# A change to a kernel

A Trainium2 kernel in raw Bass. Each change is traced through the code before it is run; then its result is given, and at the end why.

## The inputs

From the reference program:

~~~python
D_MODEL = 1024
BATCH = 1
SEQ = 512
DEPTH = 2
N_META = 16
BLOCK = 128
WINDOW = 128
ROPE_THETA = 10000.0
EPS = 1e-6
NEG = -1e30
SWA_HEADS = 8
SWA_KV_HEADS = 2
SWA_HEAD_DIM = 64
SWA_GROUP = SWA_HEADS // SWA_KV_HEADS
MLA_HEADS = 8
MLA_Q_RANK = 256
MLA_KV_RANK = 128
MLA_NOPE_DIM = 64
MLA_ROPE_DIM = 32
MLA_V_DIM = 64
MLA_QK_DIM = MLA_NOPE_DIM + MLA_ROPE_DIM
SWA_Q_W = SWA_HEADS * SWA_HEAD_DIM
SWA_KV_W = SWA_KV_HEADS * SWA_HEAD_DIM
MLA_OUT_W = MLA_HEADS * MLA_V_DIM
MIX_W = SWA_Q_W + MLA_OUT_W
IN_W = SWA_Q_W + 2 * SWA_KV_W + MLA_Q_RANK + MLA_KV_RANK + MLA_ROPE_DIM
D_FF = -(-8 * D_MODEL // (3 * 256)) * 256
kernel_name = "hymba_swa_sink_mla_hybrid"
_drawn_inputs = setup_inputs
def setup_inputs(seed: int = 0) -> dict:
    key = jax.random.key(seed)
    ks = jax.random.split(key, 20)
    f32 = jnp.float32
    nrm = lambda k, shape, scale: jax.random.normal(k, shape, f32) * scale
    gain = lambda k, shape: 1.0 + 0.02 * jax.random.normal(k, shape, f32)
    return {
        "x": nrm(ks[0], (BATCH, SEQ, D_MODEL), 1.0),
        "meta_tokens": nrm(ks[1], (N_META, D_MODEL), 1.0),
        "attn_norm": gain(ks[2], (DEPTH, D_MODEL)),
        "w_in": nrm(ks[3], (DEPTH, D_MODEL, IN_W), D_MODEL ** -0.5),
        "q_norm": gain(ks[4], (DEPTH, MLA_Q_RANK)),
        "w_q_up": nrm(ks[5], (DEPTH, MLA_Q_RANK, MLA_HEADS * MLA_QK_DIM), MLA_Q_RANK ** -0.5),
        "kv_norm": gain(ks[6], (DEPTH, MLA_KV_RANK)),
        "w_kv_up": nrm(ks[7], (DEPTH, MLA_KV_RANK, MLA_HEADS * (MLA_NOPE_DIM + MLA_V_DIM)),
                        MLA_KV_RANK ** -0.5),
        "sinks": nrm(ks[8], (DEPTH, SWA_HEADS), 1.0),
        "out_norm_swa": gain(ks[9], (DEPTH, SWA_Q_W)),
        "out_norm_mla": gain(ks[10], (DEPTH, MLA_OUT_W)),
        "w_o": nrm(ks[11], (DEPTH, MIX_W, D_MODEL), MIX_W ** -0.5),
        "ffn_norm": gain(ks[12], (DEPTH, D_MODEL)),
        "w_gate": nrm(ks[13], (DEPTH, D_MODEL, D_FF), D_MODEL ** -0.5),
        "w_up": nrm(ks[14], (DEPTH, D_MODEL, D_FF), D_MODEL ** -0.5),
        "w_down": nrm(ks[15], (DEPTH, D_FF, D_MODEL), D_FF ** -0.5),
        "final_norm": gain(ks[16], (D_MODEL,)),
    }
def setup_inputs(seed=0):
    import zlib
    import numpy as np
    out = dict(_drawn_inputs(seed))
    spreads = {}
    factors = {'q_norm': 5.653,
     'kv_norm': 2.779,
     'sinks': 3.827,
     'out_norm_swa': 3.731,
     'out_norm_mla': 3.743,
     'ffn_norm': 4.056,
     'final_norm': 2.84}
    for name, (base, spread) in spreads.items():
        noise = np.random.default_rng([zlib.crc32(name.encode()), seed]).standard_normal(out[name].shape)
        drawn = base * np.exp(spread * noise) if base else spread * noise
        out[name] = __import__('jax').numpy.asarray(drawn.astype(out[name].dtype))
    for name, factor in factors.items():
        out[name] = (out[name] * factor).astype(out[name].dtype)
    return out
~~~

## The kernel

This version passes the check below. Parts that the changes do not touch are left out, as marked.

~~~python
from contextlib import ExitStack
import numpy as np
import concourse.bass as bass
from concourse import mybir
F32 = mybir.dt.float32
F32R = mybir.dt.float32r
ALU = mybir.AluOpType
ACT = mybir.ActivationFunctionType
AX = mybir.AxisListType
P = 128
D_MODEL = 1024
DEPTH = 2
N_META = 16
SEQ = 512
T = N_META + SEQ
NB = SEQ // P
EPS = 1e-6
NEG = -1e30
HEADS = 8
SWA_DIM = 64
Q_RANK = 256
KV_RANK = 128
NOPE = 64
ROPE = 32
V_DIM = 64
SWA_SCALE = SWA_DIM ** -0.5
MLA_SCALE = (NOPE + ROPE) ** -0.5
D_FF = -(-8 * D_MODEL // (3 * 256)) * 256
KT = D_MODEL // P
FT = D_FF // P
UNIT = KT * P
CHUNK = T // 2
U_IN, U_KV, U_Q, U_O, U_GU, U_DOWN = 0, 10, 11, 13, 21, 21 + 2 * FT
DOWN_PARTS = (6, 6, 5, 5)
DOWN_AT = (0, 6, 12, 17)
UNITS = U_DOWN + KT * len(DOWN_PARTS)
RAW, SPLIT = 4, 2
O_UNITS = [(0, 0), (2, 0), (0, 1), (2, 1), (4, 0), (6, 0), (4, 1), (6, 1)]
S_RING, PT_BANK, O_BANK = 4, 5, 7
S_LONG = 512 - (T - P)
STAT_AT, ROOT_AT, MIX_AT = 42, 47, 49
PROJ = ["kva", "S1", "kr", "qa0", "qa1", "Skv", "KRS", "ka", "Sq", "q0", "q1", "q2", "q3", "va",
        "n0", "n1", "n2", "n3", "VA", "V0", "V1", "VM", "H0", "H1", "H2", "H3", "H4", "H5", "H6", "H7"]
ACT_DRAIN = ["n0", "n1", "n2", "n3"]
DRAIN = ["S1", "kva"] + [name for name in PROJ[2:] if name not in ACT_DRAIN]
UNIT_OF = {"kva": 0, "kr": 1, "qa0": 2, "qa1": 3, "ka": 4, "q0": 5, "q1": 6, "q2": 7, "q3": 8, "va": 9}
A_G = len(PROJ)
A_O = A_G + 2
A_F = A_O + KT
A_D = A_F + 2 * FT + 1
ACCS = A_D + KT
STAT_TILES = [KT, 1, 2, 4, 4, KT]
ST_ATTN, ST_KV, ST_Q, ST_SWA, ST_MLA, ST_FFN = range(6)
STATS = len(STAT_TILES)
C_ID, C_ONES, C_SEL, C_MASK, C_COS, C_SIN, C_TBL = 0, 128, 256, 320, 576, 576 + T, 576 + 2 * T
C_END = 576 + 3 * T
G_ATTN, G_FFN, G_Q, G_KV, G_SWA, G_MLA, G_SINK, G_LAYER = 0, 8, 16, 18, 19, 23, 27, 35
G_FINAL = DEPTH * G_LAYER
def build(nc, xT, consts, gains, w_in, w_kv, w_q, w_o, w_gate, w_up, w_down, out):
    ctx = ExitStack()
    with ctx:
        base = nc.sbuf_base
        at = [-(-base // 64) * 64]
# ... lines 64 to 69 left out
        def sem(name):
            return ctx.enter_context(nc.semaphore(name))
# ... lines 72 to 81 left out
        at[0] = x0
# ... lines 83 to 106 left out
        at[0] = max(at[0], x1)
        cst = place("cst", [P, C_END])
# ... lines 109 to 128 left out
        ms = place("ms", [N_META, HEADS, N_META + 1], offset=z)
        mrow = place("mrow", [N_META, 3, HEADS], offset=z + 640)
        mpT = place("mpT", [N_META, HEADS * N_META], offset=z + 768)
# ... lines 132 to 141 left out
        ps = ctx.enter_context(nc.psum_tensor("ps", [P, 8, 512], F32))
# ... lines 143 to 149 left out
        acc_ready = sem("acc_ready")
        drained = sem("drained")
# ... lines 152 to 174 left out
        pv_done = sem("pv_done")
        o_copied = sem("o_copied")
        m_pe = sem("m_pe")
        m_dve = sem("m_dve")
        m_exp = sem("m_exp")
        mixf_ready = sem("mixf_ready")
        mixh_ready = sem("mixh_ready")
        mix_ready = sem("mix_ready")
# ... lines 183 to 188 left out
        def unit0(L):
            return L * UNITS
        def acc0(L):
            return L * ACCS
        def stat(L, k):
            return L * STATS + k
        def made0(L, k):
            return L * sum(STAT_TILES) + sum(STAT_TILES[:k])
        def added0(L, k):
            return made0(L, k) + stat(L, k)
# ... lines 199 to 203 left out
        def wait_sum_read(eng, L, k):
            if stat(L, k):
                eng.wait_ge(acc_ready, (stat_acc(L, k - 1) if k else stat_acc(L - 1, STATS - 1)) + 1)
# ... lines 207 to 228 left out
        def first(L):
            return 0 if L < DEPTH - 1 else N_META
        def chunks(L):
            return [(0, CHUNK), (CHUNK, CHUNK)] if L < DEPTH - 1 else [(N_META, SEQ)]
        def acc_view(slot, L, lo=0, hi=P):
            if slot == "pT":
                return ps[lo:hi, PT_BANK:PT_BANK + 2, 0:CHUNK] if L < DEPTH - 1 else ps[lo:hi, PT_BANK, 0:SEQ]
            if L < DEPTH - 1:
                return ps[lo:hi, 2 * slot:2 * slot + 2, 0:CHUNK]
            return ps[lo:hi, 2 * slot, 0:SEQ]
        def tok_view(tile, L):
            if L < DEPTH - 1:
                return tile.rearrange("p (c n) -> p c n", c=2)
            return tile[:, N_META:T]
        def f32(ap):
            return ap.bitcast(F32)
        def drain_rank(name):
            return DRAIN.index(name) + 1
# ... lines 247 to 253 left out
        BLOCKS = list(attn_blocks())
        GB = len(BLOCKS) // 2
        def key_range(g, b):
            diag = N_META + P * b
            if g == 0 and b:
                return diag - P, 2 * P, [b - 1, b], False
            return 0, diag + P, list(range(b + 1)), True
        def s_view(g, b, n):
            if g and b == NB - 1:
                return ps[:, 3:5, :].rearrange("p c n -> p (c n)")[:, S_LONG:S_LONG + n]
            return ps[:, b, 0:n]
# ... lines 265 to 269 left out
        def pieces(g, b):
            _, _, blocks, meta = key_range(g, b)
            return [0] * meta + [N_META * meta + P * x for x in range(len(blocks))]
        def mix_tile(part, t):
            if t < 4:
                return (mix_hi_a if part == "hi" else mix_lo_a)[:, t, :]
            return (mix_hi_b if part == "hi" else mix_lo_b)[:, t - 4, :]
        def mix_part(dve, L, t, f):
            dve.wait_ge(mixh_ready, L * KT + t + 1)
            dve.tensor_tensor(mix_tile("lo", t)[:, f:], oT[:, t, f:], f32(mix_tile("hi", t)[:, f:]), ALU.subtract)\
               .then_inc(mix_ready, 1)
        def ffn_u(dve, u_part, L, m, f):
            g = L * G_LAYER + G_FFN + m
            dve.wait_ge(drained, acc0(L) + A_O + m + 1)
            u_part(m, gn[:, g:g + 1], f, 2 * KT * L + KT + m)
# ... lines 285 to 354 left out
        def _(act):
            def hi(n, width=UNIT, it=0):
                act.wait_ge(raw_landed[n % RAW], it * 16 + 16 * (n // RAW + 1))
                if n >= SPLIT:
                    wait_used(act, n - SPLIT, it)
                act.activation(w_hi[:, n % SPLIT, 0:width], raw[:, n % RAW, 0:width], ACT.Copy)\
                   .then_inc(hi_ready, 1)
            def square(src, L, k, j, f=0, step=0):
                act.wait_ge(sq_added, step + (added0(L, k) + j + 1))
                if not isinstance(step, int):
                    act.nop(nofuse=True)
                act.activation(sq[:, f:], src, ACT.Square).then_inc(sq_made, 1)
            def gained(m, gain, f):
                act.activation(u_hi[:, m, f:], h[:, m, f:], ACT.Copy, scale=gain).then_inc(uh_ready, 1)
            def root(L, k, dst, f=0):
                act.wait_ge(var_ready, stat(L, k) + 1)
                act.activation(dst[:, f:], var[:, f:], ACT.Sqrt).then_inc(r_ready, 1)
            def latent_squares(L, j, k, jj):
                act.wait_ge(drained, acc0(L) + drain_rank(["kva", "qa0", "qa1"][j]))
                square(c_raw[:, j, :], L, k, jj)
            def latent_hi(L, j):
                act.wait_ge(latent_ready, 3 * L + j + 1)
                act.activation(c_hi[:, j, :], c_raw[:, j, :], ACT.Copy).then_inc(ch_ready, 1)
            def rotary_keys(L, j):
                act.wait_ge(drained, acc0(L) + drain_rank("KRS"))
                act.activation(k_mla[64:P, 2 * j:2 * j + 2, :], kr_sum.unsqueeze(1).broadcast_to([64, 2, T]),
                               ACT.Copy).then_inc(krope_ready, 1)
# ... lines 382 to 389 left out
            def swap(L, name, scale, before):
# ... lines 391 to 395 left out
                for qd in range(4):
                    o = 32 * (qd ^ 1)
                    ins = act.activation(swapped[o:o + 32, :].rearrange("p (c n) -> p c n", c=2),
                                         ps[32 * qd:32 * qd + 32, 2 * s:2 * s + 2, 0:CHUNK],
                                         ACT.Copy, scale=scale)
                ins.then_inc(swap_ready, 1)
            def attention(L):
                u0, f = L * len(BLOCKS), first(L)
                def copy_pT(i):
                    g, _, b, _, _ = BLOCKS[i]
                    U = u0 + i
                    w = len(pieces(g, b))
                    act.wait_ge(pT_done, U + 1)
                    if U >= 2:
                        act.wait_ge(pv_done, U - 1)
                    act.activation(pT[:, U % 2, 0:w * P], turned(U, 0, w), ACT.Copy).then_inc(pT_copied, 1)
                def exponential(i):
                    g, _, b, _, _ = BLOCKS[i]
                    U = u0 + i
                    n = key_range(g, b)[1] + (1 if g == 0 else 0)
                    c = U % S_RING
                    act.wait_ge(max_ready, U + 1)
                    if U >= S_RING:
                        act.wait_ge(pT_done, U - S_RING + 1)
                    act.activation(probs[:, c, 0:n], s_view(g, b, n), ACT.Exp, bias=neg_max[:, c:c + 1],
                                   accum_out=row_sum[:, c:c + 1]).then_inc(exp_ready, 1)
                for i in range(len(BLOCKS) + 4):
                    if 3 <= i < len(BLOCKS) + 3:
                        copy_pT(i - 3)
                    if i < len(BLOCKS):
                        exponential(i)
                    if i >= 13 and (i - 13) % 8 == 0:
                        pair_squares(L, (i - 13) // 8)
                    if i == ROOT_AT:
                        root(L, ST_SWA, r_kv, f)
                    if i >= MIX_AT + 1 and (i - MIX_AT - 1) % 2 == 0 and (i - MIX_AT - 1) // 2 < 4:
                        mix_part(L, (i - MIX_AT - 1) // 2)
                pair_squares(L, 7)
            def pair_squares(L, p):
                act.wait_ge(o_copied, L * 8 + p + 1)
                square(oT[:, p, first(L):], L, ST_SWA + p // 4, p % 4, first(L))
            def mix_part(L, t):
                f = first(L)
                act.wait_ge(mixf_ready, L * KT + t + 1)
                act.activation(mix_tile("hi", t)[:, f:], oT[:, t, f:], ACT.Copy).then_inc(mixh_ready, 1)
            def meta_attention(L, g):
                w = N_META + (1 if g == 0 else 0)
                act.wait_ge(m_dve, 20 * L + 10 * g + 4)
                act.activation(ms[:, :, 0:w], ms[:, :, 0:w], ACT.Exp).then_inc(m_exp, 1)
            hi(0)
            for m in range(KT):
# ... lines 447 to 453 left out
            for L in range(DEPTH):
# ... lines 455 to 479 left out
                hi(n0 + 12)
                hi(n0 + 13)
                hi(n0 + 14)
                if L < DEPTH - 1:
                    for g in range(2):
                        meta_attention(L, g)
                attention(L)
                root(L, ST_MLA, r_q, f)
                for t in range(4, KT):
                    mix_part(L, t)
                for j, (m0, half) in enumerate(O_UNITS):
                    hi(n0 + U_O + j + 2)
                    if half:
                        for m in (m0, m0 + 1):
                            act.wait_ge(drained, acc0(L) + A_O + m + 1)
                            gained(m, gn[:, gl + G_FFN + m:gl + G_FFN + m + 1], f)
                            square(h[:, m, f:], L, ST_FFN, m, f)
                def silu(p, step=0):
                    act.wait_ge(drained, step * 2 + (acc0(L) + A_F + 2 * p + 2))
                    act.activation(gate[:, p % 2, f:], gate[:, p % 2, f:], ACT.Silu).then_inc(silu_done, 1)
                def act_part(p, at_tile, step=0):
# ... lines 501 to 539 left out
        def _(dve):
            def lo(n, width=UNIT, it=0):
                dve.wait_ge(hi_ready, it * 4 + (n + 1))
                dve.tensor_tensor(w_lo[:, n % SPLIT, 0:width], raw[:, n % RAW, 0:width],
                                  f32(w_hi[:, n % SPLIT, 0:width]), ALU.subtract).then_inc(lo_ready, 1)
# ... lines 545 to 550 left out
            def mean_square(L, k, a, slot, count, f_layer, rank=None, part=None):
                s = stat(L, k)
                v = tok_view(var[:, :], f_layer)
                if part:
                    q0 = first(f_layer) + (part - 1) * (T - first(f_layer)) // 4
                    q1 = first(f_layer) + part * (T - first(f_layer)) // 4
                    dve.wait_ge(drained, a + 1)
                    ins = dve.reciprocal(var[:, q0:q1], var[:, q0:q1])
                    if part == 4:
                        ins.then_inc(var_ready, 1)
                    return
                rank = a + 1 if rank is None else rank
                dve.wait_ge(acc_ready, a + 1)
                if s:
                    dve.wait_ge(r_ready, s)
                dve.tensor_scalar(v, acc_view(slot, f_layer), 1.0 / count, EPS, ALU.mult, ALU.add)\
                   .then_inc(drained, 1)
                if part == 0:
                    return
                dve.wait_ge(drained, rank)
                dve.reciprocal(v, v).then_inc(var_ready, 1)
            def two(ap):
                return ap.rearrange("p (c n) -> p c n", c=2)
            def proj_wait(L, name):
                a = PROJ.index(name)
                dve.wait_ge(acc_ready, acc0(L) + a + 1)
                return a % 4
            def bank(s, lo_=0, hi_=P):
                return ps[lo_:hi_, 2 * s:2 * s + 2, 0:CHUNK]
            def scaled(L, name, dst, table, lo_=0, hi_=P):
                s = proj_wait(L, name)
                return dve.tensor_tensor(two(dst), bank(s, lo_, hi_), two(table), ALU.mult)
            def rotate(L, name, dst, scale, j):
# ... lines 584 to 590 left out
                dve.wait_ge(rot_step, 2 * (5 * L + j) + 2)
                dve.tensor_tensor(dst, rot_a[:, :], rot_b[:, :], ALU.add).then_inc(drained, 1)
            def latent(L, j):
                k = ST_KV if j == 0 else ST_Q
# ... lines 595 to 600 left out
            def latent_lo(L, j):
                dve.wait_ge(ch_ready, 3 * L + j + 1)
                dve.tensor_tensor(c_lo[:, j, :], c_raw[:, j, :], f32(c_hi[:, j, :]), ALU.subtract)\
                   .then_inc(c_ready, 1)
            def values(L, name, dst, dst_meta):
                s = proj_wait(L, name)
                dve.tensor_copy(dst, ps[:, 2 * s, :].rearrange("p (b n) -> p b n", b=NB))
                dve.tensor_copy(dst_meta, ps[0:N_META, 2 * s + 1, 0:P]).then_inc(drained, 1)
            def meta_attention(L, g):
                n0 = 20 * L + 10 * g
                w = N_META + (1 if g == 0 else 0)
                mask = cst[0:N_META, C_MASK + P:C_MASK + P + N_META].unsqueeze(1)\
                    .broadcast_to([N_META, 4, N_META])
                dve.wait_ge(m_pe, 3 * (2 * L + g) + 1)
                for e in range(2):
                    s_four = ps[0:N_META, 6 + e, 0:P].rearrange("p (h n) -> p h n", h=4)[:, :, 0:N_META]
                    ins = dve.tensor_tensor(ms[:, 4 * e:4 * e + 4, 0:N_META], s_four, mask, ALU.add)
                ins.then_inc(m_dve, 1)
                sink = gn[0:N_META, L * G_LAYER + G_SINK:L * G_LAYER + G_SINK + HEADS]
                dve.tensor_copy(ms[:, :, N_META], sink).then_inc(m_dve, 1)
                dve.wait_ge(m_dve, n0 + 2)
                dve.tensor_reduce(mrow[:, 0, :], ms[:, :, 0:w], AX.X, ALU.max).then_inc(m_dve, 1)
                dve.wait_ge(m_dve, n0 + 3)
                dve.tensor_tensor(ms[:, :, 0:w], ms[:, :, 0:w],
                                  mrow[:, 0, :].unsqueeze(2).broadcast_to([N_META, HEADS, w]),
                                  ALU.subtract).then_inc(m_dve, 1)
                dve.wait_ge(m_exp, 2 * L + g + 1)
                dve.tensor_reduce(mrow[:, 1, :], ms[:, :, 0:w], AX.X, ALU.add).then_inc(m_dve, 1)
                dve.wait_ge(m_dve, n0 + 5)
                dve.reciprocal(mrow[:, 2, :], mrow[:, 1, :]).then_inc(m_dve, 1)
                dve.wait_ge(m_dve, n0 + 6)
                dve.tensor_tensor(ms[:, :, 0:N_META], ms[:, :, 0:N_META],
                                  mrow[:, 2, :].unsqueeze(2).broadcast_to([N_META, HEADS, N_META]),
                                  ALU.mult).then_inc(m_dve, 1)
                dve.wait_ge(m_pe, 3 * (2 * L + g) + 2)
                dve.tensor_copy(mpT[:, :], ps[0:N_META, 5, 0:HEADS * N_META]).then_inc(m_dve, 1)
                dve.wait_ge(m_pe, 3 * (2 * L + g) + 3)
                dve.tensor_copy(oT[:, 4 * g:4 * g + 4, 0:N_META],
                                ps[:, 6, 0:4 * N_META].rearrange("p (t n) -> p t n", t=4)).then_inc(m_dve, 2)
            def attention(L):
                u0, f = L * len(BLOCKS), first(L)
                def put_sink(i):
                    g, head, b, _, _ = BLOCKS[i]
                    n = key_range(g, b)[1]
                    col = L * G_LAYER + G_SINK + head
                    dve.wait_ge(s_ready, u0 + i + 1)
                    dve.tensor_copy(ps[:, b, n:n + 1], gn[:, col:col + 1]).then_inc(sink_put, 1)
                def row_max(i):
                    g, head, b, _, _ = BLOCKS[i]
                    U = u0 + i
                    n = key_range(g, b)[1]
                    c = U % S_RING
                    dve.wait_ge(s_ready, U + 1)
                    if g == 0:
                        n += 1
                        dve.wait_ge(sink_put, L * GB + i + 1)
                    if U >= S_RING:
                        dve.wait_ge(exp_ready, U - S_RING + 1)
                    dve.tensor_reduce(neg_max[:, c:c + 1], s_view(g, b, n), AX.X, ALU.max, negate=True)\
                       .then_inc(max_ready, 1)
                def normalise(i):
                    g, _, b, _, _ = BLOCKS[i]
                    U = u0 + i
                    c = U % S_RING
                    dve.wait_ge(exp_ready, U + 1)
                    if U >= S_RING:
                        dve.wait_ge(p_ready, U - S_RING + 1)
                    dve.reciprocal(inv_sum[:, c:c + 1], row_sum[:, c:c + 1]).then_inc(inv_ready, 1)
                    dve.wait_ge(inv_ready, U + 1)
                    cols = probs[:, c, 0:key_range(g, b)[1]]
                    dve.tensor_scalar(cols, cols, inv_sum[:, c:c + 1], None, ALU.mult).then_inc(p_ready, 1)
                def copy_o(p):
                    dve.wait_ge(pv_done, u0 + 8 * p + 8)
                    dve.tensor_copy(oT[:, p, N_META:], ps[:, O_BANK, :]).then_inc(o_copied, 1)
                put_sink(0)
                for i in range(len(BLOCKS) + 4):
                    if i >= 12 and (i - 12) % 8 == 0:
                        copy_o((i - 12) // 8)
                    if i < len(BLOCKS):
                        row_max(i)
                    if 1 <= i <= len(BLOCKS):
                        normalise(i - 1)
                    if i + 1 < GB:
                        put_sink(i + 1)
                    if i == STAT_AT:
                        mean_square(L, ST_SWA, acc0(L) + A_G, "pT", 4 * P, L, part=0)
                    if STAT_AT < i <= STAT_AT + 4:
                        mean_square(L, ST_SWA, acc0(L) + A_G, "pT", 4 * P, L, part=i - STAT_AT)
                    if i >= MIX_AT and (i - MIX_AT) % 2 == 0 and (i - MIX_AT) // 2 < 4:
                        mix_full(L, (i - MIX_AT) // 2)
                    if i >= MIX_AT + 3 and (i - MIX_AT - 3) % 2 == 0 and (i - MIX_AT - 3) // 2 < 4:
                        mix_part(dve, L, (i - MIX_AT - 3) // 2, f)
                copy_o(7)
            def mix_full(L, t):
                f, g = first(L), t // 4
                gain = gn[:, L * G_LAYER + G_SWA + t:][:, 0:1]
                if t % 4 == 0:
                    dve.wait_ge(r_ready, stat(L, ST_SWA + g) + 1)
                dve.scalar_tensor_tensor(out=oT[:, t, f:], in0=oT[:, t, f:], scalar=gain, in1=(r_kv, r_q)[g][:, f:],
                                         op0=ALU.mult, op1=ALU.mult).then_inc(mixf_ready, 1)
# ... lines 701 to 708 left out
            dve.tensor_copy(ident_r[:, :], ident).then_inc(masks_ready, 1)
            dve.tensor_copy(mask_r[:, :], cst[:, C_MASK:C_MASK + 2 * P]).then_inc(masks_ready, 1)
            for L in range(DEPTH):
                n0, a0, f = unit0(L), acc0(L), first(L)
# ... lines 713 to 755 left out
                for j in range(HEADS):
# ... lines 757 to 759 left out
                    dve.scalar_tensor_tensor(out=two(q_mla[:, j, :]), in0=bank(s), scalar=MLA_SCALE, in1=two(tbl),
                                             op0=ALU.mult, op1=ALU.mult)\
                       .then_inc(drained, 1 if j < HEADS - 1 else 1 + len(ACT_DRAIN))
                    if j % 4 == 3:
                        lo(n0 + 13 + j // 4)
                if L < DEPTH - 1:
                    for g in range(2):
                        meta_attention(L, g)
                attention(L)
                mean_square(L, ST_MLA, a0 + A_G + 1, "pT", 4 * P, L)
                for t in range(4, KT):
                    mix_full(L, t)
                    if t > 4:
                        mix_part(dve, L, t - 1, f)
                mix_part(dve, L, KT - 1, f)
                def add_h(a, slot, m, hn, step=0, at_m=None):
                    at_m = m if at_m is None else at_m
                    dve.wait_ge(acc_ready, step + (a + 1))
                    hv = tok_view(h[:, at_m, :], L)
                    dve.tensor_tensor(hv, hv, acc_view(slot, L), ALU.add).then_inc(drained, 1)
                for j, (m0, half) in enumerate(O_UNITS):
                    lo(n0 + U_O + j + 2)
                    if half:
                        for m in (m0, m0 + 1):
                            add_h(a0 + A_O + m, m % 4, m, 0)
                            if m:
                                ffn_u(dve, u_part, L, m - 1, f)
                ffn_u(dve, u_part, L, KT - 1, f)
                def scale_acc(a, slot, dst, step=0):
                    dve.wait_ge(acc_ready, step + (a + 1))
                    dve.tensor_tensor(tok_view(dst, L), acc_view(slot, L), tok_view(r_main[:, :], L), ALU.mult)\
                       .then_inc(drained, 1)
                def act_part(p, tile, step=0):
                    dve.wait_ge(acth_ready, step + (L * FT + p + 1))
                    dve.tensor_tensor(act_lo[:, tile, f:], up[:, p % 2, f:], f32(act_hi[:, tile, f:]),
                                      ALU.subtract).then_inc(act_ready, 1)
# ... lines 796 to 852 left out
        def _(pe):
            def split_products(outs, n, tiles, rhs, begin, end):
                for x, (j, k, m_cols) in enumerate(tiles):
                    wh = w_hi[:, n % SPLIT, j:j + m_cols]
                    wl = w_lo[:, n % SPLIT, j:j + m_cols]
                    for y, (w, r) in enumerate(((wh, rhs[0]), (wh, rhs[1]), (wl, rhs[0]))):
                        for o, (c, cn) in outs:
                            mm = pe.matmul(o, w, (r(k) if callable(r) else r[:, k, :])[:, c:c + cn], start=begin and x == 0 and y == 0,
                                           stop=end and x == len(tiles) - 1 and y == 2)
                return mm
            def acc_outs(slot, L, m_cols=P):
                if slot == "pT":
                    return [(ps[:, PT_BANK + c, 0:cn], (k, cn)) for c, (k, cn) in enumerate(chunks(L))]
                return [(ps[0:m_cols, 2 * slot + c, 0:cn], (k, cn)) for c, (k, cn) in enumerate(chunks(L))]
            def ones_product(slot, L, f):
                for o, (c, cn) in acc_outs(slot, L):
                    mm = pe.matmul(o, ones, sq_sum[:, c:c + cn], start=True, stop=True)
                return mm
            def statistics(L, k, slot, f_layer):
                pe.wait_ge(sq_added, added0(L, k) + STAT_TILES[k] + 1 if k or L < DEPTH else
                           added0(DEPTH, 0) + KT + 1)
                ones_product(slot, f_layer, 0).then_inc(acc_ready, 1)
            def project(L):
                n0, a0 = unit0(L), acc0(L)
                for a, name in enumerate(PROJ):
# ... lines 878 to 920 left out
                    elif name[0] == "n":
# ... lines 922 to 926 left out
                        mm = split_products(acc_outs(slot, 0), n, [(j * P, 0, P)], (c_hi, c_lo), True, True)
                        mm.then_inc(acc_ready, 1)
                    else:
                        j = int(name[1])
# ... lines 931 to 934 left out
                        mm = split_products(acc_outs(slot, 0), n, [(at_, 1, P), (at_ + P, 2, P)],
                                            (c_hi, c_lo), True, True)
                        mm.then_inc(acc_ready, 1)
            def q_rows(g, head, c0, cn):
                if g == 0:
                    r = 64 * (head // 4)
                    return q_swa[r:r + 64, head % 4, c0:c0 + cn]
                return q_mla[:, head, c0:c0 + cn]
            def k_rows(g, head, c0, cn):
                if g == 0:
                    r = 64 * (head // 4)
                    return k_swa[r:r + 64, c0:c0 + cn]
                return k_mla[:, head, c0:c0 + cn]
            def v_rows(g, head, b):
                c = 64 * (head // 4) if g == 0 else 64 * head
                if b is None:
                    return (v_swa_meta if g == 0 else v_mla_meta)[:, c:c + 64]
                return (v_swa if g == 0 else v_mla)[:, b, c:c + 64]
            def meta_attention(L, g):
                c0 = 20 * L + 10 * g
                for head in range(HEADS):
                    mm = pe.matmul(ps[0:N_META, 6 + head // 4, 32 * (head % 4):32 * (head % 4) + N_META], q_rows(g, head, 0, N_META),
                                   k_rows(g, head, 0, N_META), start=True, stop=True)
                mm.then_inc(m_pe, 1)
                pe.wait_ge(m_dve, c0 + 7)
                for head in range(HEADS):
                    mm = pe.transpose(ps[0:N_META, 5, N_META * head:N_META * head + N_META],
                                      ms[:, head, 0:N_META], cst[0:N_META, C_ID:C_ID + N_META])
                mm.then_inc(m_pe, 1)
                pe.wait_ge(m_dve, c0 + 8)
                for head in range(HEADS):
                    p, half = (head % 4, head // 4) if g == 0 else (head // 2, head % 2)
                    mm = pe.matmul(ps[64 * half:64 * half + 64, 6, N_META * p:N_META * p + N_META],
                                   v_rows(g, head, None), mpT[:, N_META * head:N_META * head + N_META],
                                   start=True, stop=True)
                mm.then_inc(m_pe, 1)
                pe.wait_ge(m_dve, c0 + 10)
            def attention(L):
                u0 = L * len(BLOCKS)
                def scores(i):
                    g, head, b, _, _ = BLOCKS[i]
                    U = u0 + i
                    k0, n, _, _ = key_range(g, b)
                    if i >= S_RING:
                        pe.wait_ge(exp_ready, U - S_RING + 1)
                        if g and b == NB - 1:
                            pe.wait_ge(pT_copied, U - S_RING + 1)
                    q = q_rows(g, head, N_META + P * b, P)
                    if g and b == NB - 1:
                        pe.matmul(ps[:, 3, S_LONG:512], q, k_rows(g, head, 0, n - P), start=True, stop=True)
                        pe.matmul(ps[:, 4, 0:P], q, k_rows(g, head, n - P, P), start=True, stop=False)
                        out_, m0 = ps[:, 4, 0:P], P
                    else:
                        pe.matmul(ps[:, b, 0:n], q, k_rows(g, head, k0, n), start=True, stop=False)
                        masked = min(n, 2 * P) if g == 0 else P
                        out_, m0 = ps[:, b, n - masked:n], 2 * P - masked
                    pe.matmul(out_, ident_r[:, :], mask_r[:, m0:2 * P], start=False, stop=True)\
                      .then_inc(s_ready, 1)
                def turn(i):
                    g, _, b, _, _ = BLOCKS[i]
                    U = u0 + i
                    pe.wait_ge(p_ready, U + 1)
                    if i >= 2:
                        pe.wait_ge(pT_copied, U - 1)
                    for x, c in enumerate(pieces(g, b)):
                        mm = pe.transpose(turned(U, x), probs[:, U % S_RING, c:c + P], ident)
                    mm.then_inc(pT_done, 1)
                def outputs(i):
                    g, head, b, p, half = BLOCKS[i]
                    U = u0 + i
                    _, _, blocks, meta = key_range(g, b)
                    pe.wait_ge(pT_copied, U + 1)
                    if i % 8 == 0 and U:
                        pe.wait_ge(o_copied, U // 8)
                    o = ps[64 * half:64 * half + 64, O_BANK, P * b:P * b + P]
                    c0 = P if meta else 0
                    if meta:
                        pe.matmul(o, v_rows(g, head, None), pT[0:N_META, U % 2, 0:P], start=True, stop=False)
                    for x, kb in enumerate(blocks):
                        mm = pe.matmul(o, v_rows(g, head, kb), pT[:, U % 2, c0 + P * x:c0 + P * x + P],
                                       start=x == 0 and not meta, stop=x == len(blocks) - 1)
                    mm.then_inc(pv_done, 1)
                scores(0)
                for i in range(len(BLOCKS) + 4):
                    if 2 <= i < len(BLOCKS) + 2:
                        turn(i - 2)
                    if i + 1 < len(BLOCKS):
                        scores(i + 1)
                    if i >= 4:
                        outputs(i - 4)
                    if i == STAT_AT:
                        pe.wait_ge(pT_copied, u0 + STAT_AT - 1)
                        statistics(L, ST_SWA, "pT", L)
                        pe.wait_ge(drained, acc0(L) + A_G + 1)
            for L in range(DEPTH):
                n0, a0 = unit0(L), acc0(L)
                project(L)
                pe.wait_ge(drained, a0 + A_G)
                pe.wait_ge(masks_ready, 2)
                pe.wait_ge(krope_ready, 4 * (L + 1))
                if L < DEPTH - 1:
                    for g in range(2):
                        meta_attention(L, g)
                attention(L)
                def unit(n, slot, tiles, rhs, begin, end, step=0):
                    pe.wait_ge(lo_ready, step + (n + 1))
                    split_products(acc_outs(slot, L), n, tiles, rhs, begin, end)\
                        .then_inc(acc_ready if end else unit_used, 1)
                whole = [(k * P, k, P) for k in range(KT)]
                mix = (lambda t: mix_tile("hi", t), lambda t: mix_tile("lo", t))
                pe.wait_ge(mix_ready, L * KT + 4)
                for j, (m0, half) in enumerate(O_UNITS):
                    n = n0 + U_O + j
                    pe.wait_ge(lo_ready, n + 1)
                    for e in range(2):
                        m = m0 + e
                        if not half and m >= 4:
                            pe.wait_ge(drained, a0 + A_O + m - 3)
                        if not half and m == 3:
                            pe.wait_ge(o_copied, 8 * L + 8)
                        for k in range(4):
                            if half:
                                pe.wait_ge(mix_ready, L * KT + 4 + k + 1)
                            mm = split_products(acc_outs(m % 4, L), n, [((4 * e + k) * P, 4 * half + k, P)], mix,
                                                half == 0 and k == 0, half == 1 and k == 3)
                        if half:
                            mm.then_inc(acc_ready, 1)
                    if not half:
                        mm.then_inc(o_half_used, 1)
                    if j == 0:
                        statistics(L, ST_MLA, "pT", L)
                        pe.wait_ge(drained, a0 + A_G + 2)
                a1 = a0 + A_F
                pe.wait_ge(drained, a1)
                for j, i_acc in enumerate((0, 2, 3, 4)):
                    if j == 0:
                        pe.wait_ge(lo_ready, n0 + U_GU + 1)
                        for k in range(KT):
                            pe.wait_ge(u_ready, 2 * KT * L + KT + k + 1)
                            mm = split_products(acc_outs(0, L), n0 + U_GU, [whole[k]], (u_hi, u_lo), k == 0,
                                                k == KT - 1)
                        mm.then_inc(acc_ready, 1)
                        statistics(L, ST_FFN, 1, L)
                        continue
                    if i_acc == 4:
                        pe.wait_ge(drained, a1 + 2)
                    unit(n0 + U_GU + j, i_acc % 4, whole, (u_hi, u_lo), True, True)
                with pe.Fori(0, FT // 2 - 1) as i:
                    for c in range(4):
                        pe.wait_ge(drained, i * 4 + (a1 + 5 + c - 3))
                        unit(n0 + U_GU + 4 + c, (5 + c) % 4, whole, (u_hi, u_lo), True, True, step=i * 4)
                a2 = a0 + A_D
# ... lines 1087 to 1097 left out
    def angles(d):
        inv = np.float32(10000.0) ** (-np.arange(0, d, 2, dtype=np.float32) / np.float32(d))
        return inv.astype(np.float32)[:, None] * pos[None, :]
# ... lines 1101 to 1125 left out
def _tiles(w, k_tiles):
    L, K, M = w.shape
    return w.reshape(L, k_tiles, P, M // P, P).transpose(0, 3, 2, 1, 4)
def _o_units(w):
    units = [w[:, m:m + 2, :, 4 * half:4 * half + 4].transpose(0, 2, 1, 3, 4).reshape(DEPTH, P, UNIT)
             for m, half in O_UNITS]
    return np.stack(units, axis=1)
def _columns(g):
    return g.reshape(-1, P).T
def kernel(x, meta_tokens, attn_norm, w_in, q_norm, w_q_up, kv_norm, w_kv_up, sinks,
# ... lines 1136 to 1164 left out
    args = [nc.dram_tensor(k, a.shape, mybir.dt.from_np(a.dtype), kind="ExternalInput").ap()
            for k, a in arrays.items()]
    args.append(nc.dram_tensor("out_t", (KT, P, SEQ), F32, kind="ExternalOutput").ap())
# ... lines 1168 to 1171 left out
~~~

## The check

Each version is built for the chip and then run in the instruction-level simulator with its race detector on. The run must end, and the outputs must be finite and agree with the reference within bounds. A version can fail by a data race, a semaphore race, a deadlock, NaN or inf, wrong values, a read of memory that it has not written, or a refusal by the build. The simulator fills memory that was never written with NaN and refuses most reads of bytes that still belong to an earlier tile.

## Change 1, to the kernel above

~~~diff
--- before.py
+++ after.py
@@ -39,6 +39,7 @@
 S_RING, PT_BANK, O_BANK = 4, 5, 7
 S_LONG = 512 - (T - P)
 STAT_AT, ROOT_AT, MIX_AT = 42, 47, 49
+META_AT, META_BANK = (1, 14), 4
 PROJ = ["kva", "S1", "kr", "qa0", "qa1", "Skv", "KRS", "ka", "Sq", "q0", "q1", "q2", "q3", "va",
         "n0", "n1", "n2", "n3", "VA", "V0", "V1", "VM", "H0", "H1", "H2", "H3", "H4", "H5", "H6", "H7"]
 ACT_DRAIN = ["n0", "n1", "n2", "n3"]
@@ -424,6 +425,9 @@
                         copy_pT(i - 3)
                     if i < len(BLOCKS):
                         exponential(i)
+                    for g in range(2 if L < DEPTH - 1 else 0):
+                        if i == META_AT[g] + 2:
+                            meta_exponential(L, g)
                     if i >= 13 and (i - 13) % 8 == 0:
                         pair_squares(L, (i - 13) // 8)
                     if i == ROOT_AT:
@@ -433,12 +437,14 @@
                 pair_squares(L, 7)
             def pair_squares(L, p):
                 act.wait_ge(o_copied, L * 8 + p + 1)
+                if p % 4 == 0 and L < DEPTH - 1:
+                    act.wait_ge(m_dve, 20 * L + 10 * (p // 4 + 1))
                 square(oT[:, p, first(L):], L, ST_SWA + p // 4, p % 4, first(L))
             def mix_part(L, t):
                 f = first(L)
                 act.wait_ge(mixf_ready, L * KT + t + 1)
                 act.activation(mix_tile("hi", t)[:, f:], oT[:, t, f:], ACT.Copy).then_inc(mixh_ready, 1)
-            def meta_attention(L, g):
+            def meta_exponential(L, g):
                 w = N_META + (1 if g == 0 else 0)
                 act.wait_ge(m_dve, 20 * L + 10 * g + 4)
                 act.activation(ms[:, :, 0:w], ms[:, :, 0:w], ACT.Exp).then_inc(m_exp, 1)
@@ -480,20 +486,23 @@
                 hi(n0 + 12)
                 hi(n0 + 13)
                 hi(n0 + 14)
-                if L < DEPTH - 1:
-                    for g in range(2):
-                        meta_attention(L, g)
                 attention(L)
+                hi(n0 + U_O + 2)
                 root(L, ST_MLA, r_q, f)
                 for t in range(4, KT):
                     mix_part(L, t)
+                    if t == 5:
+                        hi(n0 + U_O + 3)
                 for j, (m0, half) in enumerate(O_UNITS):
-                    hi(n0 + U_O + j + 2)
+                    if 2 <= j < KT - 1:
+                        hi(n0 + U_O + j + 2)
                     if half:
                         for m in (m0, m0 + 1):
                             act.wait_ge(drained, acc0(L) + A_O + m + 1)
                             gained(m, gn[:, gl + G_FFN + m:gl + G_FFN + m + 1], f)
                             square(h[:, m, f:], L, ST_FFN, m, f)
+                    if j == KT - 1:
+                        hi(n0 + U_O + j + 2)
                 def silu(p, step=0):
                     act.wait_ge(drained, step * 2 + (acc0(L) + A_F + 2 * p + 2))
                     act.activation(gate[:, p % 2, f:], gate[:, p % 2, f:], ACT.Silu).then_inc(silu_done, 1)
@@ -606,24 +615,25 @@
                 s = proj_wait(L, name)
                 dve.tensor_copy(dst, ps[:, 2 * s, :].rearrange("p (b n) -> p b n", b=NB))
                 dve.tensor_copy(dst_meta, ps[0:N_META, 2 * s + 1, 0:P]).then_inc(drained, 1)
-            def meta_attention(L, g):
+            def meta_masked(L, g):
                 n0 = 20 * L + 10 * g
                 w = N_META + (1 if g == 0 else 0)
                 mask = cst[0:N_META, C_MASK + P:C_MASK + P + N_META].unsqueeze(1)\
-                    .broadcast_to([N_META, 4, N_META])
-                dve.wait_ge(m_pe, 3 * (2 * L + g) + 1)
-                for e in range(2):
-                    s_four = ps[0:N_META, 6 + e, 0:P].rearrange("p (h n) -> p h n", h=4)[:, :, 0:N_META]
-                    ins = dve.tensor_tensor(ms[:, 4 * e:4 * e + 4, 0:N_META], s_four, mask, ALU.add)
-                ins.then_inc(m_dve, 1)
+                    .broadcast_to([N_META, HEADS, N_META])
                 sink = gn[0:N_META, L * G_LAYER + G_SINK:L * G_LAYER + G_SINK + HEADS]
                 dve.tensor_copy(ms[:, :, N_META], sink).then_inc(m_dve, 1)
+                dve.wait_ge(m_pe, 3 * (2 * L + g) + 1)
+                scores = ps[0:N_META, META_BANK, 0:256].rearrange("p (h n) -> p h n", h=HEADS)[:, :, 0:N_META]
+                dve.tensor_tensor(ms[:, :, 0:N_META], scores, mask, ALU.add).then_inc(m_dve, 1)
                 dve.wait_ge(m_dve, n0 + 2)
                 dve.tensor_reduce(mrow[:, 0, :], ms[:, :, 0:w], AX.X, ALU.max).then_inc(m_dve, 1)
                 dve.wait_ge(m_dve, n0 + 3)
                 dve.tensor_tensor(ms[:, :, 0:w], ms[:, :, 0:w],
                                   mrow[:, 0, :].unsqueeze(2).broadcast_to([N_META, HEADS, w]),
                                   ALU.subtract).then_inc(m_dve, 1)
+            def meta_probs(L, g):
+                n0 = 20 * L + 10 * g
+                w = N_META + (1 if g == 0 else 0)
                 dve.wait_ge(m_exp, 2 * L + g + 1)
                 dve.tensor_reduce(mrow[:, 1, :], ms[:, :, 0:w], AX.X, ALU.add).then_inc(m_dve, 1)
                 dve.wait_ge(m_dve, n0 + 5)
@@ -632,11 +642,14 @@
                 dve.tensor_tensor(ms[:, :, 0:N_META], ms[:, :, 0:N_META],
                                   mrow[:, 2, :].unsqueeze(2).broadcast_to([N_META, HEADS, N_META]),
                                   ALU.mult).then_inc(m_dve, 1)
+            def meta_turned(L, g):
                 dve.wait_ge(m_pe, 3 * (2 * L + g) + 2)
-                dve.tensor_copy(mpT[:, :], ps[0:N_META, 5, 0:HEADS * N_META]).then_inc(m_dve, 1)
+                dve.tensor_copy(mpT[:, :], ps[0:N_META, META_BANK, 256:256 + HEADS * N_META]).then_inc(m_dve, 1)
+            def meta_out(L, g):
                 dve.wait_ge(m_pe, 3 * (2 * L + g) + 3)
                 dve.tensor_copy(oT[:, 4 * g:4 * g + 4, 0:N_META],
-                                ps[:, 6, 0:4 * N_META].rearrange("p (t n) -> p t n", t=4)).then_inc(m_dve, 2)
+                                ps[:, META_BANK, 384:384 + 4 * N_META].rearrange("p (t n) -> p t n", t=4))\
+                   .then_inc(m_dve, 2)
             def attention(L):
                 u0, f = L * len(BLOCKS), first(L)
                 def put_sink(i):
@@ -682,6 +695,10 @@
                         normalise(i - 1)
                     if i + 1 < GB:
                         put_sink(i + 1)
+                    for g in range(2 if L < DEPTH - 1 else 0):
+                        for step, work in ((1, meta_masked), (3, meta_probs), (5, meta_turned), (8, meta_out)):
+                            if i == META_AT[g] + step:
+                                work(L, g)
                     if i == STAT_AT:
                         mean_square(L, ST_SWA, acc0(L) + A_G, "pT", 4 * P, L, part=0)
                     if STAT_AT < i <= STAT_AT + 4:
@@ -762,29 +779,30 @@
                        .then_inc(drained, 1 if j < HEADS - 1 else 1 + len(ACT_DRAIN))
                     if j % 4 == 3:
                         lo(n0 + 13 + j // 4)
-                if L < DEPTH - 1:
-                    for g in range(2):
-                        meta_attention(L, g)
                 attention(L)
                 mean_square(L, ST_MLA, a0 + A_G + 1, "pT", 4 * P, L)
+                lo(n0 + U_O + 2)
                 for t in range(4, KT):
                     mix_full(L, t)
                     if t > 4:
                         mix_part(dve, L, t - 1, f)
                 mix_part(dve, L, KT - 1, f)
+                lo(n0 + U_O + 3)
                 def add_h(a, slot, m, hn, step=0, at_m=None):
                     at_m = m if at_m is None else at_m
                     dve.wait_ge(acc_ready, step + (a + 1))
                     hv = tok_view(h[:, at_m, :], L)
                     dve.tensor_tensor(hv, hv, acc_view(slot, L), ALU.add).then_inc(drained, 1)
                 for j, (m0, half) in enumerate(O_UNITS):
-                    lo(n0 + U_O + j + 2)
+                    if 2 <= j < KT - 1:
+                        lo(n0 + U_O + j + 2)
                     if half:
                         for m in (m0, m0 + 1):
                             add_h(a0 + A_O + m, m % 4, m, 0)
                             if m:
                                 ffn_u(dve, u_part, L, m - 1, f)
                 ffn_u(dve, u_part, L, KT - 1, f)
+                lo(n0 + U_O + KT + 1)
                 def scale_acc(a, slot, dst, step=0):
                     dve.wait_ge(acc_ready, step + (a + 1))
                     dve.tensor_tensor(tok_view(dst, L), acc_view(slot, L), tok_view(r_main[:, :], L), ALU.mult)\
@@ -950,25 +968,29 @@
                 if b is None:
                     return (v_swa_meta if g == 0 else v_mla_meta)[:, c:c + 64]
                 return (v_swa if g == 0 else v_mla)[:, b, c:c + 64]
-            def meta_attention(L, g):
-                c0 = 20 * L + 10 * g
+            def meta_scores(L, g):
+                if g:
+                    pe.wait_ge(m_dve, 20 * L + 10)
                 for head in range(HEADS):
-                    mm = pe.matmul(ps[0:N_META, 6 + head // 4, 32 * (head % 4):32 * (head % 4) + N_META], q_rows(g, head, 0, N_META),
-                                   k_rows(g, head, 0, N_META), start=True, stop=True)
+                    mm = pe.matmul(ps[0:N_META, META_BANK, 32 * head:32 * head + N_META],
+                                   q_rows(g, head, 0, N_META), k_rows(g, head, 0, N_META), start=True, stop=True)
                 mm.then_inc(m_pe, 1)
-                pe.wait_ge(m_dve, c0 + 7)
+            def meta_turn(L, g):
+                pe.wait_ge(m_dve, 20 * L + 10 * g + 7)
                 for head in range(HEADS):
-                    mm = pe.transpose(ps[0:N_META, 5, N_META * head:N_META * head + N_META],
-                                      ms[:, head, 0:N_META], cst[0:N_META, C_ID:C_ID + N_META])
+                    c = 256 + N_META * head
+                    mm = pe.transpose(ps[0:N_META, META_BANK, c:c + N_META], ms[:, head, 0:N_META],
+                                      cst[0:N_META, C_ID:C_ID + N_META])
                 mm.then_inc(m_pe, 1)
-                pe.wait_ge(m_dve, c0 + 8)
+            def meta_outputs(L, g):
+                pe.wait_ge(m_dve, 20 * L + 10 * g + 8)
                 for head in range(HEADS):
                     p, half = (head % 4, head // 4) if g == 0 else (head // 2, head % 2)
-                    mm = pe.matmul(ps[64 * half:64 * half + 64, 6, N_META * p:N_META * p + N_META],
+                    c = 384 + N_META * p
+                    mm = pe.matmul(ps[64 * half:64 * half + 64, META_BANK, c:c + N_META],
                                    v_rows(g, head, None), mpT[:, N_META * head:N_META * head + N_META],
                                    start=True, stop=True)
                 mm.then_inc(m_pe, 1)
-                pe.wait_ge(m_dve, c0 + 10)
             def attention(L):
                 u0 = L * len(BLOCKS)
                 def scores(i):
@@ -980,6 +1002,8 @@
                         if g and b == NB - 1:
                             pe.wait_ge(pT_copied, U - S_RING + 1)
                     q = q_rows(g, head, N_META + P * b, P)
+                    if i == GB + NB - 1 and L < DEPTH - 1:
+                        pe.wait_ge(m_dve, 20 * L + 20)
                     if g and b == NB - 1:
                         pe.matmul(ps[:, 3, S_LONG:512], q, k_rows(g, head, 0, n - P), start=True, stop=True)
                         pe.matmul(ps[:, 4, 0:P], q, k_rows(g, head, n - P, P), start=True, stop=False)
@@ -1022,6 +1046,10 @@
                         scores(i + 1)
                     if i >= 4:
                         outputs(i - 4)
+                    for g in range(2 if L < DEPTH - 1 else 0):
+                        for step, work in ((0, meta_scores), (4, meta_turn), (7, meta_outputs)):
+                            if i == META_AT[g] + step:
+                                work(L, g)
                     if i == STAT_AT:
                         pe.wait_ge(pT_copied, u0 + STAT_AT - 1)
                         statistics(L, ST_SWA, "pT", L)
@@ -1032,9 +1060,6 @@
                 pe.wait_ge(drained, a0 + A_G)
                 pe.wait_ge(masks_ready, 2)
                 pe.wait_ge(krope_ready, 4 * (L + 1))
-                if L < DEPTH - 1:
-                    for g in range(2):
-                        meta_attention(L, g)
                 attention(L)
                 def unit(n, slot, tiles, rhs, begin, end, step=0):
                     pe.wait_ge(lo_ready, step + (n + 1))
@@ -1046,27 +1071,28 @@
                 for j, (m0, half) in enumerate(O_UNITS):
                     n = n0 + U_O + j
                     pe.wait_ge(lo_ready, n + 1)
-                    for e in range(2):
-                        m = m0 + e
-                        if not half and m >= 4:
-                            pe.wait_ge(drained, a0 + A_O + m - 3)
-                        if not half and m == 3:
-                            pe.wait_ge(o_copied, 8 * L + 8)
-                        for k in range(4):
-                            if half:
-                                pe.wait_ge(mix_ready, L * KT + 4 + k + 1)
-                            mm = split_products(acc_outs(m % 4, L), n, [((4 * e + k) * P, 4 * half + k, P)], mix,
+                    for k in range(4):
+                        if half:
+                            pe.wait_ge(mix_ready, L * KT + 4 + k + 1)
+                        for m in (m0, m0 + 1):
+                            if not half and k == 0 and m >= 4:
+                                pe.wait_ge(drained, a0 + A_O + m - 3)
+                            if not half and k == 0 and m == 3:
+                                pe.wait_ge(o_copied, 8 * L + 8)
+                            mm = split_products(acc_outs(m % 4, L), n,
+                                                [((4 * (m - m0) + k) * P, 4 * half + k, P)], mix,
                                                 half == 0 and k == 0, half == 1 and k == 3)
-                        if half:
-                            mm.then_inc(acc_ready, 1)
+                            if half and k == 3:
+                                mm.then_inc(acc_ready, 1)
                     if not half:
                         mm.then_inc(o_half_used, 1)
                     if j == 0:
                         statistics(L, ST_MLA, "pT", L)
                         pe.wait_ge(drained, a0 + A_G + 2)
                 a1 = a0 + A_F
-                pe.wait_ge(drained, a1)
                 for j, i_acc in enumerate((0, 2, 3, 4)):
+                    if i_acc < 4:
+                        pe.wait_ge(drained, a0 + A_O + 4 + i_acc + 1)
                     if j == 0:
                         pe.wait_ge(lo_ready, n0 + U_GU + 1)
                         for k in range(KT):
@@ -1074,6 +1100,7 @@
                             mm = split_products(acc_outs(0, L), n0 + U_GU, [whole[k]], (u_hi, u_lo), k == 0,
                                                 k == KT - 1)
                         mm.then_inc(acc_ready, 1)
+                        pe.wait_ge(drained, a0 + A_O + 4 + 2)
                         statistics(L, ST_FFN, 1, L)
                         continue
                     if i_acc == 4:
~~~

### Trace

1. Hunks in order.
 - Constants `META_AT = (1, 14)`, `META_BANK = 4`.
 - ACT loop: `meta_exponential` at i = META_AT[g]+2; `pair_squares` gains an `m_dve` wait.
 - ACT tail: `hi(U_O+2)` and `hi(U_O+3)` move earlier, and the last `hi` moves after the squares.
 - DVE meta work is cut into four parts; the PSUM source moves from banks 5/6/7 to bank 4 at columns 0–255, 256–383 and 384–447. The sink copy comes first.
 - DVE loop calls these at META_AT+1, 3, 5, 8; the `lo` calls move to match.
 - PE meta work is cut into three parts at META_AT+0, 4, 7, all in bank 4; scores(35) waits for `m_dve`.
 - PE output projection becomes k-outer, m-inner; the single `drained, a1` wait becomes per-slot waits.

2. Does `m_dve` still count to 10 per group? The sink copy gives 1, the mask add 2, the max 3, the subtract 4, the sum 5, the reciprocal 6, the multiply 7, the `mpT` copy 8, and the `oT` copy adds 2 for 10. The waits at 2, 3, 4, 5, 6, 7, 8 and 10 name the same producers as before. The swap of the first two is covered by `dve.wait_ge(m_dve, n0 + 2)`.

3. Can the interleaving deadlock? For g=0:
 - PE scores at i=1 follow scores(2), which has no ring wait. DVE masks at i=2.
 - ACT exponentiates at i=3 after `exponential(3)`, which needs row_max(3); DVE i=3 has no meta step.
 - DVE probs at i=4 wait for ACT i=3. PE turns at i=5 on `m_dve` 7 from DVE i=4; that trip's turn(3) needs normalise(3), also DVE i=4.
 - DVE copies at 6, PE outputs at 8, DVE out at 9.
 
 For g=1 the PE steps are 14, 18, 21, ACT is 16, and DVE is 15, 17, 19, 22. PE at 14 waits for `m_dve` 10 from DVE 9. ACT `pair_squares(0)` at i=13 wants 10, already due at DVE 9; pair 4 at i=45 wants 20, due at DVE 22. Every wait points to an earlier trip, so no cycle.

4. Is bank 4 free while meta work holds it? Group-0 scores use `ps[:, b, ...]`, b 0 to 3; group 0's turned probabilities start at bank 5 (`turned` is left out) and outputs are in bank 7. Only g=1, b=3 reaches bank 4. `attn_blocks` is left out; with b fastest the first such block is GB+NB-1 = 35, which has `pe.wait_ge(m_dve, 20 * L + 20)`. Layer 1 has no meta work. The projection's slot 2 held bank 4 before, and `pe.wait_ge(drained, a0 + A_G)` stands before attention.

5. PE against DVE in bank 4: the transposes wait for `m_dve` 7, after the score read at 2. The outputs wait for 8, after the transpose read. Group 1's scores wait for 10, after the output read. Each DVE read waits for `m_pe`. This pair is ordered in both directions.

6. PE against PE in bank 4: what do the eight score matmuls share? The output is now `ps[0:N_META, META_BANK, 32 * head:32 * head + N_META]` for all heads. For g=0, `q_rows` returns `q_swa[r:r + 64, ...]` with `r = 64 * (head // 4)`, and `k_rows` likewise. Heads 0–3 thus contract over partitions 0–63, the row tile at 0, and heads 4–7 over partitions 64–127, the row tile at 64. Both write partitions 0–15, one quadrant.

7. By hand, g=0: head 3 writes bank 4 columns 96–111 from rows 0–63; head 4 writes bank 4 columns 128–143 from rows 64–127. They are adjacent PE instructions, with only one `.then_inc(m_pe, 1)` after head 7. No wait stands between them. The Trainium skill's PSUM page says different row tiles may not access one PSUM bank at once, that software must keep them apart, and that 4 or more fp32 columns from two row tiles in one bank and quadrant raised the collision error. Here there are 16 columns.

8. Does program order on PE separate them? The TensorE page has matmuls starting and ending in program order, but row tiles on distinct row groups run concurrently, with starts about 4 ns apart. Start and end order therefore does not rule out overlap, and disjoint columns do not help. The removed code wrote `6 + head // 4`: heads 0–3 in bank 6 and 4–7 in bank 7, one bank per row tile. The change drops that separation, so heads 3 and 4 conflict in bank 4.

9. Do g=1 or the other meta matmuls add to this? `q_mla[:, head, ...]` has one row span for all heads. The transposes and outputs contract over partitions 0–15; the output halves differ only in column tile, which the page allows. Each has `start=True` and none accumulates, so cleared bits do no harm. The finding is confined to g=0's scores.

10. Overlays: `ms`, `mrow` and `mpT` sit at `offset=z`, and their life now reaches into attention. What else lies at z is left out, so nothing is concluded. The early sink copy for g=1 touches column 16 only. Group 0's exponential and sum over it are ordered by `m_exp` and `m_dve`, and the transposes read 0:16.

11. Output projection `hi`/`lo`: `hi(U_O+2)` needs unit U_O used, which is PE j=0 and needs only `mix_ready` 4 from inside attention. `hi(U_O+3)` after t=5 needs PE j=1, which needs `drained` A_G+2; DVE gives that before its mix work. DVE's mix_part(6) waits for ACT's t=6, after that `hi`; PE j=1 does not wait for it. The middle trip j=4 waits for `drained` of m=0 and 1, from j=2. The last `hi` is U_O+9 with `lo(n0 + U_O + KT + 1)`, the same unit. `wait_used` is left out.

12. k-outer accumulation puts m0 and m0+1 in different banks, so neither start flag clears the other's bits. The acc_ready order is still m0, then m0+1. The new drains A_O+5, +6, +7, +8 free slots 0, 1, 2, 3, last held by m=4 to 7. Those close.

13. Weighing: counts, wait cycles and slot reuse close. Group 0's meta scores remain: two row tiles writing one PSUM bank and quadrant back to back with nothing between. It arises in layer 0 at trip i=1, before any other suspect place. The remaining doubt is whether the check models concurrency of two row tiles on the one tensor engine. The forecast is a PSUM bank conflict, reported as a data race.

Verdict before the run: it fails with a data race (chance of passing: 33 in 100).

### Result

The version failed with a data race.

~~~text
PsumBankConflict: PSUM bank conflict (core 0): PE WRITE(ps) and the earlier PE WRITE(ps) both use PSUM bank 4, partitions 0-31, and nothing orders them: the earlier instruction is PE instruction #638 and engine PE is only synchronized with PE instructions through #628. PSUM collision: two Tensor Engine matmuls from different row tiles (stationary operands at SBUF partitions 0 and 64, tiling mode 64x32) write the same PSUM bank quadrant (partitions 0-15 and 0-15) without ordering. The PE array runs different row tiles of one tiling mode concurrently; on trn2 this is NRT error 1004 (PSUM_COLLISION) at 4 or more fp32 columns per matmul and silently wrong sums at 1-2 columns.
Prior Instruction I-5109 :  PE Matmult out=[dt.float32@ps_set+2144:[[4096, 16], [1, 16]]] in=[dt.float32@k_swa_58_set:[[528, 64], [1, 16]], dt.float32@q_swa_57_set+1584:[[2112, 64], [1, 16]]] start_tensor_calc=True stop_tensor_calc=True tile_size=(64, 32) tile_position=(0, 0) 
Current Instruction I-5110 :  PE Matmult out=[dt.float32@ps_set+2176:[[4096, 16], [1, 16]]] in=[dt.float32@k_swa_58_set+33792:[[528, 64], [1, 16]], dt.float32@q_swa_57_set+135168:[[2112, 64], [1, 16]]] start_tensor_calc=True stop_tensor_calc=True tile_size=(64, 32) tile_position=(64, 0) 
~~~

## Trying a fix

Steps 6 to 8 found it. Instructions I-5109 and I-5110 are heads 3 and 4: `ps_set+2144` and `+2176` are bank 4, columns 96 and 128, with tile positions (0, 0) and (64, 0). The repair tried here makes head 4 wait for head 3's completion.

~~~diff
--- before.py
+++ after.py
@@ -177,4 +177,5 @@
         o_copied = sem("o_copied")
         m_pe = sem("m_pe")
+        m_half = sem("m_half")
         m_dve = sem("m_dve")
         m_exp = sem("m_exp")
@@ -975,4 +976,7 @@
                     mm = pe.matmul(ps[0:N_META, META_BANK, 32 * head:32 * head + N_META],
                                    q_rows(g, head, 0, N_META), k_rows(g, head, 0, N_META), start=True, stop=True)
+                    if g == 0 and head == HEADS // 2 - 1:
+                        mm.then_inc(m_half, 1)
+                        pe.wait_ge(m_half, L + 1)
                 mm.then_inc(m_pe, 1)
             def meta_turn(L, g):
~~~

Head 3's matmul raises `m_half` on completion and PE waits for it before head 4, so the row tiles no longer overlap in bank 4. The `m_pe` thresholds stay unchanged, and the new count is reached once, in layer 0, without another engine, so no deadlock arises. The main risk is a fault that the first message hid, likely in the overlay at `z`, whose neighbours are left out; every printed wait closes. Chance of passing: 80 in 100.

The patched version passed the check.

The run confirms that the printed conflict is gone and that no later fault stops the check; the patched version was not run on a chip. The patch cures the fault: head 4 waits for head 3's completion, which orders the two row tiles in the shared bank and quadrant. It gives up the overlap of group 0's two row tiles there. The further fault that the try named as its main risk, in the overlay at `z`, was a guess at left-out lines and did not appear.

## Why change 1 failed

The deciding rule comes from the Trainium skill's PSUM page: different row tiles of one tiling mode must not write one bank and quadrant at once, and software must order them. The removed `6 + head // 4` had given each row tile its own bank.

A chip would meet this fault too: 16 fp32 columns lie above the 4 from which the page gives the collision error. This kernel on a chip: not run.

The trace in hindsight. The forecast was right, and by the true cause. Steps 6 to 8 decided it and hold; step 7 named the very pair.

One detail of step 9 is loose: `start=True` is printed on the score and output matmuls, while the `pe.transpose` calls carry no such argument. Its conclusion, that the finding is confined to group 0's scores, stands.

Step 3's last sentence is too broad. The waits of the meta work for other engines do point to earlier trips, but `exponential(3)` in ACT trip 3 waits for `row_max(3)` in DVE trip 3. No cycle follows, because `row_max(3)` needs only earlier trips: scores(3) from PE trip 2 and its sink from DVE trip 2.

Step 11 says that PE j=0 needs only `mix_ready` 4. The code also has `pe.wait_ge(lo_ready, n + 1)` there; DVE raises that count with `lo(n0 + 13 + j // 4)` before attention, so the step's conclusion stands.

Step 4's first use of bank 4 by block 35, scored in PE trip 34, assumed the order in the left-out `attn_blocks`. Step 10 left the overlay at z open, and step 11 rested on the left-out `wait_used`. The patched version keeps those lines, so the check accepts them. Step 13's doubt, whether two row tiles on one engine are modelled, is settled: they are.

To carry over. When a change packs matmul outputs that used separate PSUM banks into one, compare the start partitions of the contraction operands: two row tiles of one tiling mode writing the same bank and quadrant need a completion wait or an explicit drain between them, even on one engine and in disjoint columns.
